# A change to a kernel

A Trainium2 kernel in Tile. Each change is traced through the code before it is run; then its result is given, and at the end why.

## The inputs

From the reference program:

~~~python
D_MODEL = 1024
BATCH = 1
SEQ = 512
DEPTH = 1
N_MEM = 256
D_MIX = D_MODEL
POOL_WIDTH = D_MIX // 2
POOL_WINDOWS = (2, 4, 8, 16)
POOL_GROUPS = len(POOL_WINDOWS)
POOL_GROUP_DIM = POOL_WIDTH // POOL_GROUPS
SGU_WIDTH = D_MIX - POOL_WIDTH
SGU_HEADS = 4
SGU_HEAD_DIM = SGU_WIDTH // SGU_HEADS
CHUNK = 128
D_IN_PROJ = POOL_WIDTH + 2 * SGU_WIDTH
XATTN_HEADS = 4
XATTN_HEAD_DIM = D_MODEL // XATTN_HEADS
D_FF = 2816
CONV_WIDTH = 3
EPS = 1e-6
ATTN_HEADS = 8
HEAD_DIM = 64
ATTN_WIDTH = ATTN_HEADS * HEAD_DIM
CONV_WIDTH_2 = D_MODEL - ATTN_WIDTH
CONV_KERNEL = 31
FFN_KERNEL = 3
BLOCK_Q = 128
IN_WIDTH = 3 * ATTN_WIDTH + 2 * CONV_WIDTH_2
_drawn_inputs = setup_inputs
def setup_inputs(seed=0):
    out = dict(first_inputs(seed))
    for name, value in second_inputs(seed + 1).items():
        if name != "x":
            out[name + "_2"] = value
    return out
def setup_inputs(seed=0):
    import zlib
    import numpy as np
    out = dict(_drawn_inputs(seed))
    spreads = {}
    factors = {'sgu_g': 3.735,
     'sgu_b': 2.856,
     'norm_xattn_g': 8.0,
     'mem_norm_g': 7.955,
     'conv_b': 4.377,
     'norm1_g_2': 5.606,
     'q_norm_g_2': 8.0,
     'k_norm_g_2': 8.0,
     'conv_dw_b_2': 8.0,
     'conv_ln_g_2': 24.484,
     'conv_ln_b_2': 47.431,
     'norm2_g_2': 5.4,
     'ffn_dw_b_2': 31.167,
     'norm_ffn_g': 3.893}
    for name, (base, spread) in spreads.items():
        noise = np.random.default_rng([zlib.crc32(name.encode()), seed]).standard_normal(out[name].shape)
        drawn = base * np.exp(spread * noise) if base else spread * noise
        out[name] = __import__('jax').numpy.asarray(drawn.astype(out[name].dtype))
    for name, factor in factors.items():
        out[name] = (out[name] * factor).astype(out[name].dtype)
    return out
~~~

## The kernel

This version passes the check below.

~~~python
from contextlib import ExitStack, nullcontext
import numpy as np
import concourse.bass as bass
import concourse.tile as tile
from concourse import mybir
from concourse._compat import with_exitstack
from concourse.masks import make_identity
F32 = mybir.dt.float32
F32R = mybir.dt.float32r
I32 = mybir.dt.int32
AF = mybir.ActivationFunctionType
ALU = mybir.AluOpType
AX = mybir.AxisListType
P = 128
T = 512
NT = T // P
D = 1024
KC = D // P
M = 256
NF = 22
PARTS = ((0, 8), (8, 8), (16, 6))
EPS = 1e-6
NTAP = 31
HD = 64
UNIT = 2048
NWARM = 14
NFIRST = 56
PIECES = ((0, 1), (1, 2), (2, 4), (4, 6), (6, 8))
def _plan():
    plan = []
    plan += [("w_in", "sta", (2 * u, 2 * u + 1)) for u in range(2)]
    plan += [("w_in", "mov", (1024, 4 * h)) for h in range(2)]
    plan += [("w_in", "sta", (4 + 2 * u, 5 + 2 * u)) for u in range(2)]
    plan += [("wk", "sta", (2 * u, 2 * u + 1)) for u in range(4)]
    plan += [("w_out", "sta", (2 * u, 2 * u + 1)) for u in range(4)]
    plan += [("wq", "sta", (2 * u, 2 * u + 1)) for u in range(4)]
    plan += [("wv", "mov", (512 * c, 4 * h)) for c in range(2) for h in range(2)]
    plan += [("wo", "sta", (2 * u, 2 * u + 1)) for u in range(4)]
    def ffn(up, down):
        ups = [[(up, "sta", (i, NF + i)) for i in range(f0, f0 + n)] for f0, n in PARTS]
        dns = [[(down, "dwn", (2 * u, f0, n)) for u in range(4)] for f0, n in PARTS]
        return ups[0] + ups[1] + dns[0] + ups[2] + dns[1] + dns[2]
    plan += ffn("w_up", "w_down")
    glu = [[("w_in_2", "sta", (12 + i, 16 + i))] for i in range(4)]
    qkv = [[("w_in_2", "mov", (512 * c, 4 * h)) for h in range(2)] for c in range(3)]
    plan += glu[0] + glu[1] + glu[2] + qkv[1][1:] + glu[3] + qkv[2]
    plan += [("w_out_2", "hlf", (n0, k0)) for k0 in (0, 4) for n0 in (0, 4)]
    plan += ffn("w_up_2", "w_down_2")
    return plan, qkv[0] + qkv[1][:1]
PLAN, EARLY = _plan()
SUMMED = [i for i, p in enumerate(PLAN) if p[0] == "w_in_2"][1:]
SUMMED += [i for i, p in enumerate(PLAN) if p[0] == "w_out_2"][:2]
_SMALL = {}
_n = 0
for _name, _cols in (
    ("g_mix", 8), ("g_x", 8), ("g_mem", 8), ("g_ffn", 8), ("g_fin", 8), ("g_1", 8), ("g_2", 8),
    ("pool_scale", 4), ("sgu_g", 4), ("conv_w", 3 * 44), ("conv_b", 44), ("qg", 1), ("kg", 1),
    ("dw_w", NTAP * 4), ("dw_b", 4), ("ln_g", 4), ("ln_b", 4), ("fdw_w", 3 * NF), ("fdw_b", NF),
    ("inv", 4 * 16),
):
    _SMALL[_name] = (_n, _cols)
    _n += _cols
NSMALL = _n
@with_exitstack
def block_kernel(
    ctx: ExitStack,
    tc: tile.TileContext,
    xT: bass.AP,
    memT: bass.AP,
    wts: bass.AP,
    small: bass.AP,
    sguw: bass.AP,
    sgub: bass.AP,
    poolw: bass.AP,
    outT: bass.AP,
):
    nc = tc.nc
    pe, act, dve, pool, sp = nc.tensor, nc.scalar, nc.vector, nc.gpsimd, nc.sync
    const = ctx.enter_context(tc.tile_pool(name="const", bufs=1))
    slots = ctx.enter_context(tc.tile_pool(name="slots", bufs=1))
    wp = ctx.enter_context(tc.tile_pool(name="wp", bufs=2))
    tp = ctx.enter_context(tc.tile_pool(name="tp", bufs=4))
    psp = ctx.enter_context(tc.tile_pool(name="psp", bufs=3, space=bass.MemoryType.PSUM))
    pss = ctx.enter_context(tc.tile_pool(name="pss", bufs=1, space=bass.MemoryType.PSUM))
    def pair():
        return psp.tile([P, 2, 512], F32, tag="pp", name="pp")
    def single(i=None):
        state["bank"] = 1 - state["bank"] if i is None else i
        tag = f"ps{state['bank']}"
        return pss.tile([P, 512], F32, tag=tag, name=tag)
    def t4():
        return tp.tile([P, 1056], F32, tag="t4", name="t4", bufs=3)
    def t2():
        return tp.tile([P, 512], F32, tag="t2", name="t2", bufs=2)
    def col(n):
        return tp.tile([P, n], F32, tag=f"col{n}", name=f"col{n}", bufs=6 if n == 16 else 8)
    def keep(name, n=4):
        return const.tile([P, n], F32, tag=name, name=name)
    def v3(tl, a, b):
        return tl[:, : a * b].rearrange("p (a b) -> p a b", a=a)
    def mm3(out, wh, wl, xh, xl, start, stop, **kw):
        pe.matmul(out, wh, xh, start=start, stop=False, **kw)
        pe.matmul(out, wh, xl, start=False, stop=False, **kw)
        pe.matmul(out, wl, xh, start=False, stop=stop, **kw)
    def identity(out, in_, scale=1.0, bias=0.0):
        act.activation(out, in_, AF.Identity, scale=scale, bias=bias)
    def copy_split(hi, lo, src):
        act.copy(hi, src)
        return dve.tensor_tensor(lo, src, hi.bitcast(F32), ALU.subtract)
    def dve_split(hi, lo, src):
        dve.tensor_copy(hi, src)
        dve.tensor_tensor(lo, src, hi.bitcast(F32), ALU.subtract)
    def scale_split(hi, lo, src, g):
        act.activation(hi, src, AF.Identity, scale=g)
        dve.scalar_tensor_tensor(lo, src, g, hi.bitcast(F32), ALU.mult, ALU.subtract)
    def over2(ap, n=2):
        return ap.unsqueeze(1).to_broadcast([P, n, ap.shape[-1]])
    def slot(name, dt=F32R, cols=2048):
        return slots.tile([P, cols], dt, tag=name, name=name)
    def part(tl, a, b, at=0):
        return tl[:, at : at + a * b].rearrange("p (a b) -> p a b", a=a)
    class Chunks:
        def __init__(self, tiles, w=T):
            self.n = UNIT // w
            self.tiles = [part(tl, self.n, w) for tl in tiles]
        def __getitem__(self, ix):
            p, k, t = ix
            if isinstance(k, slice):
                i = k.start // self.n
                return self.tiles[i][p, k.start - i * self.n : k.stop - i * self.n, t]
            return self.tiles[k // self.n][p, k % self.n, t]
    def whole(name, dt=F32R):
        return Chunks([slot(name + "0", dt), slot(name + "1", dt)])
    def half(name, a, b, dt=F32R):
        return part(slot(name, dt), a, b)
    state = {"next": 0, "ready": [], "bank": 0}
    def prep(pieces=((0, 8),), before=None, between=None, early=None, slots=None):
        i = state["next"] if early is None else len(PLAN) + early
        if i == len(PLAN) and early is None:
            return
        if early is None:
            state["next"] += 1
        _, kind, place = (PLAN + EARLY)[i]
        n = place[2] * 256 if kind == "dwn" else UNIT
        raw = wp.tile([P, UNIT], F32, tag="raw", name="raw")
        hi = slot(slots[0]) if slots else wp.tile([P, UNIT], F32R, tag="whi", name="whi")
        lo = slot(slots[1]) if slots else wp.tile([P, UNIT], F32R, tag="wlo", name="wlo")
        for a, b in pieces:
            cs = slice(a * n // 8, b * n // 8)
            if before:
                before(a, b)
            sp.dma_start(out=raw[:, cs], in_=wts[i][:, cs])
        for a, b in pieces:
            cs = slice(a * n // 8, b * n // 8)
            if between:
                between(a, b)
            act.copy(hi[:, cs], raw[:, cs])
            if early is None and i in SUMMED:
                act.activation(lo[:, cs], raw[:, cs], AF.Copy, scale=-1.0)
                pool.dma_start(out=lo[:, cs].bitcast(F32), in_=raw[:, cs], accum_op=ALU.add)
            else:
                dve.tensor_tensor(lo[:, cs], raw[:, cs], hi[:, cs].bitcast(F32), ALU.subtract)
        if kind == "hlf":
            views = tuple(w.rearrange("p (k j m) -> p k j m", k=4, j=4) for w in (hi, lo))
        elif kind == "mov":
            views = tuple(w.rearrange("p (k n) -> p k n", k=4) for w in (hi, lo))
        else:
            views = tuple(w[:, :n].rearrange("p (k j m) -> p k j m", j=2, m=P) for w in (hi, lo))
        if early is None:
            state["ready"].append(views)
        return views
    def weights():
        while len(state["ready"]) < 2 and state["next"] < len(PLAN):
            prep()
        return state["ready"].pop(0)
    def sta_unit(xh, xl, nk=KC, apart=False):
        wh, wl = weights()
        pt = [single() for _ in range(2)] if apart else pair()
        order = [(k, j) for j in range(2) for k in range(nk)]
        for k, j in order if apart else sorted(order):
            mm3(pt[j] if apart else pt[:, j, :], wh[:, k, j, :], wl[:, k, j, :], xh[:, k, :],
                xl[:, k, :], k == 0, k == nk - 1)
        return pt
    def mov_stage(xh, xl, nt, early=()):
        pts = [pair() for _ in range((nt + 1) // 2)]
        early = list(early)
        for half in range(2):
            wh, wl = early.pop(0) if early else weights()
            for kk in range(4):
                k = 4 * half + kk
                for t in range(nt):
                    out = pts[t // 2][:, t % 2, :]
                    st = slice(t * P, (t + 1) * P)
                    mm3(out, xh[:, k, st], xl[:, k, st], wh[:, kk, :], wl[:, kk, :],
                        k == 0, k == KC - 1)
        return pts
    sm = const.tile([P, NSMALL], F32, tag="sm", name="sm")
    sp.dma_start(out=sm[:, :NFIRST], in_=small[:, :NFIRST])
    act.preload_act_table_set("gelu_and_others")
    def par(name, i=0, n=1):
        o = _SMALL[name][0] + i
        return sm[:, o : o + n]
    h = whole("A", F32)
    def load_x(a, b):
        sp.dma_start(out=h[:, a:b, :], in_=xT[a * P : b * P, :].rearrange("(c p) t -> p c t", p=P))
    ident = const.tile([P, P], F32, tag="ident", name="ident")
    make_identity(nc, ident)
    ones = const.tile([P, P], F32, tag="ones", name="ones")
    dve.memset(ones, 1.0)
    mhalf = const.tile([P, 32], F32, tag="mhalf", name="mhalf")
    dve.memset(mhalf, -0.5)
    negone = const.tile([P, P], F32R, tag="negone", name="negone")
    dve.tensor_scalar(negone, ones, -1.0, None, ALU.mult)
    negtri = const.tile([P, P], F32R, tag="negtri", name="negtri")
    tri = t2()
    pool.memset(tri[:, :P], -1.0)
    pool.affine_select(out=tri[:, :P], in_=tri[:, :P], compare_op=ALU.is_ge, fill=0.0, base=0,
                       pattern=[[-1, P]], channel_multiplier=1)
    dve.tensor_copy(negtri, tri[:, :P])
    identr = const.tile([P, P], F32R, tag="identr", name="identr")
    dve.tensor_copy(identr, ident)
    warm = single()
    for _ in range(NWARM):
        pe.matmul(warm.rearrange("p (a b) -> p a b", a=4), negone, over2(negone, 4),
                  start=True, stop=True)
    never = const.tile([P, P], F32R, tag="never", name="never")
    nev = t2()
    pool.memset(nev[:, :P], -1.0e30)
    pool.affine_select(out=nev[:, :P], in_=nev[:, :P], compare_op=ALU.is_ge, fill=0.0, base=0,
                       pattern=[[-1, P]], channel_multiplier=1)
    dve.tensor_copy(never, nev[:, :P])
    class Stats:
        def __init__(self, w=T, eng=None):
            self.w, self.n = w, 1024 // w
            self.eng = eng or pool
            self.tiles, self.acc = [], None
        def add(self, src, scale=None, last=False):
            sq = v3(t4(), self.n, self.w)
            if scale is None:
                act.activation(sq, src, AF.Square)
            else:
                for j in range(self.n):
                    act.activation(sq[:, j, :], src[:, j, :], AF.Square, scale=scale(j))
            sq = sq.rearrange("p a t -> p (a t)")
            if self.acc is None:
                acc = tp.tile([P, 512], F32, tag="acc", name="acc", bufs=2)
                self.acc = v3(acc, 512 // self.w, self.w)
                self.eng.tensor_tensor(acc, sq[:, :512], sq[:, 512:], ALU.add)
            else:
                acc = self.acc.rearrange("p a t -> p (a t)")
                self.eng.tensor_tensor(acc, acc, sq[:, :512], ALU.add)
                self.eng.tensor_tensor(acc, acc, sq[:, 512:], ALU.add)
            if last:
                self.tiles = [self.acc]
        def mean(self):
            return mean_col(self.tiles, self.w)
    def mean_col(tiles, w, n=D):
        nt = w // P
        ps = single()
        chunks = [tl[:, j, :] for tl in tiles for j in range(tl.shape[1])]
        for t in range(nt):
            for i, ch in enumerate(chunks):
                pe.matmul(ps[:, t : t + 1], ch[:, t * P : (t + 1) * P], ones[:, 0:1],
                          start=i == 0, stop=i == len(chunks) - 1)
        m = col(4)
        dve.tensor_scalar(m[:, :nt], ps[:, :nt], 1.0 / n, EPS, ALU.mult, ALU.add)
        return m
    def rsqrt(m, n, name=None):
        o = keep(name) if name else col(4)
        pool.tensor_tensor(o[:, :n], m[:, :n], mhalf[:, :n], ALU.pow)
        return o
    def spread(c, w=T):
        nt = w // P
        dg = t2()
        dg3 = v3(dg, nt, P)
        dve.tensor_tensor(dg3, over2(ident, nt), c[:, :nt].unsqueeze(2).to_broadcast([P, nt, P]),
                          ALU.mult)
        ps = single()
        pe.matmul(ps[:, :w], ones, dg[:, :w], start=True, stop=True)
        rb = tp.tile([P, 512], F32, tag="rb", name="rb", bufs=2)
        act.copy(rb[:, :w], ps[:, :w])
        return rb[:, :w]
    xh, xl = whole("B"), whole("C")
    st = Stats(eng=dve)
    def first(a, b):
        for j in range(a, b):
            scale_split(xh[:, j, :], xl[:, j, :], h[:, j, :], par("g_mix", j))
    prep(PIECES, load_x, first)
    sp.dma_start(out=sm[:, NFIRST:], in_=small[:, NFIRST:])
    prep()
    memr = half("D0", KC, M, F32)
    sp.dma_start(out=memr, in_=memT.rearrange("(c p) t -> p c t", p=P))
    gt = slot("G0", F32)
    sgw, plw, sgb = (part(gt, 4, P, 512 * i) for i in range(3))
    sp.dma_start(out=sgw, in_=sguw.rearrange("s (h t) -> s h t", h=4))
    sp.dma_start(out=plw, in_=poolw.rearrange("c (g d) -> c g d", g=4))
    sp.dma_start(out=sgb, in_=sgub.rearrange("o (h t) -> o h t", h=4).to_broadcast([P, 4, P]))
    for c in range(4):
        st.add(h[:, 2 * c : 2 * c + 2, :], last=c == 3)
    dh, dl = half("E0", 4, T), half("E1", 4, T)
    for u in range(2):
        pt = sta_unit(xh, xl)
        if u == 0:
            rc = rsqrt(st.mean(), NT, "rc1")
            rb = spread(rc)
        pp = v3(t4(), 2, 528)
        pool.memset(pp[:, :, :16], 0.0)
        p = pp[:, :, 16:]
        dve.tensor_tensor(p, pt, over2(rb), ALU.mult)
        s = v3(t4(), 2, 528)
        dve.tensor_tensor(s[:, :, 1:], pp[:, :, 1:], pp[:, :, :527], ALU.add)
        sums = {}
        if u == 0:
            sums[0] = s[:, 0, 16:]
            s4 = v3(t4(), 2, 528)
            dve.tensor_tensor(s4[:, 1, 16:], s[:, 1, 16:], s[:, 1, 14:526], ALU.add)
            sums[1] = s4[:, 1, 16:]
        else:
            s4 = v3(t4(), 2, 528)
            dve.tensor_tensor(s4[:, :, 3:], s[:, :, 3:], s[:, :, 1:526], ALU.add)
            dve.tensor_tensor(s[:, :, 7:], s4[:, :, 7:], s4[:, :, 3:524], ALU.add)
            sums[0] = s[:, 0, 16:]
            dve.tensor_tensor(s4[:, 1, 16:], s[:, 1, 16:], s[:, 1, 8:520], ALU.add)
            sums[1] = s4[:, 1, 16:]
        for j in range(2):
            g = 2 * u + j
            hd = col(16)
            dve.tensor_tensor(hd, sums[j][:, 0:16], par("inv", 16 * g, 16), ALU.mult)
            dve.scalar_tensor_tensor(sums[j], sums[j], 0.5 ** (g + 1), p[:, j, :],
                                     ALU.mult, ALU.subtract)
            dve.tensor_tensor(sums[j][:, 0:16], hd, p[:, j, 0:16], ALU.subtract)
            copy_split(dh[:, g, :], dl[:, g, :], sums[j])
    vps = mov_stage(xh, xl, NT)
    vsb = half("F0", NT, 512, F32)
    usb = half("F1", 4, T, F32)
    gr = slot("G1")
    sgh, sgl, plh, pll = (part(gr, 4, P, 512 * i) for i in range(4))
    memst = Stats(M)
    mh, ml = part(slot("H0", F32R, 2176), KC, M), part(slot("H1", F32R, 2176), KC, M)
    pool.affine_select(out=sgw, in_=sgw, compare_op=ALU.is_ge, fill=0.0, base=0,
                       pattern=[[0, 4], [1, P]], channel_multiplier=-1)
    copy_split(sgh, sgl, sgw)
    copy_split(plh, pll, plw)
    for c in range(KC):
        scale_split(mh[:, c, :], ml[:, c, :], memr[:, c, :], par("g_mem", c))
    for c in range(2):
        memst.add(memr[:, 4 * c : 4 * c + 4, :], last=c == 1)
    vnh, vnl = half("D0", NT, 512), half("D1", NT, 512)
    bst = tp.tile([P, NT, 6], F32, tag="bst", name="bst", bufs=1)
    mv = tp.tile([P, NT, 2], F32, tag="mv", name="mv", bufs=1)
    for t in range(NT):
        act.activation(vsb[:, t, :], vps[t // 2][:, t % 2, :], AF.Gelu, scale=rc[:, t : t + 1])
        dve.bn_stats(bst[:, t, :], vsb[:, t, :])
        dve.bn_aggr(mv[:, t, :], bst[:, t, :])
    vr = col(4)
    dve.tensor_scalar(vr, mv[:, :, 1], EPS, None, ALU.add)
    vr = rsqrt(vr, NT)
    for t in range(NT):
        dve.tensor_scalar(vsb[:, t, :], vsb[:, t, :], mv[:, t, 0:1], vr[:, t : t + 1],
                          ALU.subtract, ALU.mult)
        copy_split(vnh[:, t, :], vnl[:, t, :], vsb[:, t, :])
    for u in range(2):
        pt = sta_unit(xh, xl)
        uu = usb[:, 2 * u : 2 * u + 2, :]
        dve.tensor_tensor(uu, pt, over2(rb), ALU.mult)
        act.activation(uu, uu, AF.Gelu)
    rcm = rsqrt(memst.mean(), 2, "rcm")
    rbm = spread(rcm, M)
    yh, yl = whole("B"), whole("C")
    for u in range(2):
        pt = pair()
        for j in range(2):
            g = 2 * u + j
            mm3(pt[:, j, :], plh[:, g, :], pll[:, g, :], dh[:, g, :], dl[:, g, :], True, True)
        for j in range(2):
            g = 2 * u + j
            identity(yh[:, g, :], pt[:, j, :], scale=par("pool_scale", g))
        for j in range(2):
            g = 2 * u + j
            dve.scalar_tensor_tensor(yl[:, g, :], pt[:, j, :], par("pool_scale", g),
                                     yh[:, g, :].bitcast(F32), ALU.mult, ALU.subtract)
    kh, kl = half("E0", KC, M), half("E1", KC, M)
    for q2 in range(2):
        pt = pair()
        pv = pt.rearrange("p a (b m) -> p (a b) m", b=2)
        for u in range(2):
            wh, wl = weights()
            for j in range(2):
                for k in range(KC):
                    mm3(pv[:, 2 * u + j, :], wh[:, k, j, :], wl[:, k, j, :],
                        mh[:, k, :], ml[:, k, :], k == 0, k == KC - 1)
        kt = v3(t4(), 4, M)
        dve.tensor_tensor(kt, pv, over2(rbm, 4), ALU.mult)
        copy_split(kh[:, 4 * q2 : 4 * q2 + 4, :], kl[:, 4 * q2 : 4 * q2 + 4, :], kt)
    for u in range(2):
        pt = pair()
        for j in range(2):
            hh = 2 * u + j
            for n in range(NT):
                vs = slice(hh * P, (hh + 1) * P)
                mm3(pt[:, j, n * P : (n + 1) * P], vnh[:, n, vs], vnl[:, n, vs],
                    sgh[:, hh, :], sgl[:, hh, :], True, True)
        yt = v3(t4(), 2, 512)
        for j in range(2):
            hh = 2 * u + j
            dve.scalar_tensor_tensor(
                yt[:, j, :].rearrange("p (n t) -> p n t", n=NT),
                pt[:, j, :].rearrange("p (n t) -> p n t", n=NT),
                par("sgu_g", hh), over2(sgb[:, hh, :], NT), ALU.mult, ALU.add)
        dve.tensor_tensor(yt, yt, usb[:, 2 * u : 2 * u + 2, :], ALU.mult)
        copy_split(yh[:, 4 + 2 * u : 6 + 2 * u, :], yl[:, 4 + 2 * u : 6 + 2 * u, :], yt)
    def residual(xh, xl, nxt_h, nxt_l, g, nk=KC):
        st = Stats()
        for u in range(4):
            pt = sta_unit(xh, xl, nk)
            hu = h[:, 2 * u : 2 * u + 2, :]
            dve.tensor_tensor(hu, pt, hu, ALU.add)
            for c in (2 * u, 2 * u + 1):
                scale_split(nxt_h[:, c, :], nxt_l[:, c, :], h[:, c, :], par(g, c))
            st.add(hu, last=u == 3)
        return st
    x2h, x2l = whole("F"), whole("G")
    st = residual(yh, yl, x2h, x2l, "g_x")
    qh, ql = whole("B"), whole("C")
    for u in range(4):
        pt = sta_unit(x2h, x2l)
        if u == 0:
            rc = rsqrt(st.mean(), NT)
            rs = keep("rs")
            dve.tensor_scalar(rs, rc, 1.0 / 16.0, None, ALU.mult)
            nrs = keep("nrs")
            dve.tensor_scalar(nrs, rc, -1.0 / 16.0, None, ALU.mult)
        copy_split(qh[:, 2 * u : 2 * u + 2, :], ql[:, 2 * u : 2 * u + 2, :], pt)
    vh, vl = half("D0", 2, D), half("D1", 2, D)
    pth, ptl = whole("F"), whole("G")
    prs = {}
    def scores(t):
        pt = pair()
        sv = pt.rearrange("p a (b m) -> p (a b) m", b=2)
        tt = slice(t * P, (t + 1) * P)
        for hh in range(4):
            for e in range(2):
                c = 2 * hh + e
                mm3(sv[:, hh, :], qh[:, c, tt], ql[:, c, tt], kh[:, c, :], kl[:, c, :],
                    e == 0, e == 1)
        mx = col(4)
        dve.tensor_reduce(mx, sv, AX.X, ALU.max)
        dve.tensor_scalar(mx, mx, nrs[:, t : t + 1], None, ALU.mult)
        pr = v3(t4(), 4, M)
        sums = col(4)
        for hh in range(4):
            act.activation(pr[:, hh, :], sv[:, hh, :], AF.Exp, bias=mx[:, hh : hh + 1],
                           scale=rs[:, t : t + 1], accum_out=sums[:, hh : hh + 1])
        inv = col(4)
        dve.reciprocal(inv, sums)
        dve.tensor_tensor(pr, pr, inv.unsqueeze(2).to_broadcast([P, 4, M]), ALU.mult)
        prs[t] = pr
    vps = {}
    def values(i):
        c, hf = divmod(i, 2)
        if hf == 0:
            vps[c] = [single() for _ in range(2)]
        wh, wl = weights()
        for kk in range(4):
            k = 4 * hf + kk
            for m in range(2):
                ms = slice(m * P, (m + 1) * P)
                mm3(vps[c][m], mh[:, k, ms], ml[:, k, ms], wh[:, kk, :], wl[:, kk, :],
                    k == 0, k == KC - 1)
        if hf == 1:
            cs = slice(512 * c, 512 * c + 512)
            for m in range(2):
                scale_split(vh[:, m, cs], vl[:, m, cs], vps[c][m], rcm[:, m : m + 1])
    def turn_over(t):
        pr = prs.pop(t)
        tt = slice(t * P, (t + 1) * P)
        tr = pair().rearrange("p a (b t) -> p (a b) t", b=4)
        for hh in range(4):
            for m in range(2):
                pe.transpose(tr[:, 2 * hh + m, :], pr[:, hh, m * P : (m + 1) * P], ident)
        for i in (0, 4):
            last = act.copy(pth[:, i : i + 4, tt], tr[:, i : i + 4, :])
        for i in (0, 4):
            dve.tensor_tensor(ptl[:, i : i + 4, tt], tr[:, i : i + 4, :],
                              pth[:, i : i + 4, tt].bitcast(F32), ALU.subtract)
        return last
    scores(0)
    scores(1)
    scores(2)
    values(0)
    turn_over(0)
    scores(3)
    values(1)
    turn_over(1)
    turn_over(2)
    values(2)
    with tc.issue_after(turn_over(3).ins):
        prep()
    values(3)
    oh, ol = whole("B"), whole("C")
    for hh in range(4):
        pt = pair()
        for e in range(2):
            for m in range(2):
                vs = slice((2 * hh + e) * P, (2 * hh + e + 1) * P)
                mm3(pt[:, e, :], vh[:, m, vs], vl[:, m, vs], pth[:, 2 * hh + m, :],
                    ptl[:, 2 * hh + m, :], m == 0, m == 1)
        copy_split(oh[:, 2 * hh : 2 * hh + 2, :], ol[:, 2 * hh : 2 * hh + 2, :], pt)
    x3h, x3l = whole("F"), whole("G")
    st = residual(oh, ol, x3h, x3l, "g_ffn")
    def ffn(xh, xl, st, places, evacuate, finish, meanwhile=(), last=None):
        rb = None
        acts = {}
        def up(i):
            nonlocal rb
            f0, n = PARTS[i]
            ah, al = (whole(s) for s in places[i])
            acts[i] = ah, al
            for c in range(n):
                pt = sta_unit(xh, xl)
                if rb is None:
                    rb = spread(rsqrt(st.mean(), NT))
                prod = t2()
                evacuate(f0 + c, pt, rb, prod)
                copy_split(ah[:, c, :], al[:, c, :], prod)
        def down(i):
            n = PARTS[i][1]
            ah, al = acts[i]
            for u in range(4):
                if i == 2 and u in meanwhile:
                    meanwhile[u]()
                if i == 2 and u == 3 and last:
                    last(sta_unit(ah, al, n, apart=True))
                    return
                pt = sta_unit(ah, al, n)
                hu = h[:, 2 * u : 2 * u + 2, :]
                dve.tensor_tensor(hu, pt, hu, ALU.add)
                if i == 2:
                    finish(u)
        up(0)
        up(1)
        down(0)
        up(2)
        down(1)
        down(2)
    turn = [0]
    ht = [slot("H0", F32, 2176), slot("H1", F32, 2176)]
    def work(n):
        turn[0] = (turn[0] + 1) % 4
        return part(ht[turn[0] // 2], 2, n, 1028 * (turn[0] % 2))
    def taps(dst, hs, w, b):
        identity(dst, hs[:, 2:514], scale=w(2), bias=b)
        for k in (1, 0):
            dve.scalar_tensor_tensor(dst, hs[:, k : k + 512], w(k), dst, ALU.mult, ALU.add)
    def evac1(i, pt, rb, prod):
        hs = work(514)
        pool.memset(hs[:, :, 0:2], 0.0)
        dve.tensor_tensor(hs[:, :, 2:], pt, over2(rb), ALU.mult)
        a = work(512)
        for j in range(2):
            c = i + NF * j
            taps(a[:, j, :], hs[:, j, :], lambda k: par("conv_w", 44 * k + c), par("conv_b", c))
        act.activation(a[:, 0, :], a[:, 0, :], AF.Silu)
        dve.tensor_tensor(prod, a[:, 0, :], a[:, 1, :], ALU.mult)
    fg = keep("fg", 8)
    dve.tensor_tensor(fg, par("g_fin", 0, 8), par("g_1", 0, 8), ALU.mult)
    ph, pl = (None, None)
    st3, st4 = Stats(), Stats()
    def finish1(u):
        nonlocal ph, pl
        if ph is None:
            ph, pl = whole("B"), whole("C")
        hu = h[:, 2 * u : 2 * u + 2, :]
        st3.add(hu, last=u == 3)
        st4.add(hu, scale=lambda j: par("g_fin", 2 * u + j), last=u == 3)
        for c in (2 * u, 2 * u + 1):
            scale_split(ph[:, c, :], pl[:, c, :], h[:, c, :], fg[:, c : c + 1])
    early = []
    def split_early(j):
        early.append(prep(early=j, slots=(("F0", "F1"), ("G0", "G1"), ("E0", "E1"))[j]))
    ffn(x3h, x3l, st, (("D", "E"), ("B", "C"), ("D", "E")), evac1, finish1,
        {j: lambda j=j: split_early(j) for j in range(2)})
    cc = part(ht[0], 4, 544)
    cv = part(ht[1], 4, T)
    pool.memset(cc[:, :, 0:30], 0.0)
    tables = "natural_log_exp_and_others"
    def glu(i):
        pt = sta_unit(ph, pl)
        if i == 0:
            norms()
        ab = v3(t4(), 2, 512)
        dve.tensor_tensor(ab, pt, over2(rb2), ALU.mult)
        sig = act.activation(ab[:, 1, :], ab[:, 1, :], AF.Sigmoid)
        if i == 3:
            with tc.issue_after(sig.ins):
                act.preload_act_table_set(tables)
        return dve.tensor_tensor(cc[:, i, 30:542], ab[:, 0, :], ab[:, 1, :], ALU.mult)
    rb2 = rb3 = None
    def norms():
        nonlocal rb2, rb3
        m3, m4 = st3.mean(), st4.mean()
        r3 = rsqrt(m3, NT, "r3")
        t = col(4)
        dve.tensor_scalar(t, m4, EPS, None, ALU.subtract)
        dve.tensor_tensor(t, t, r3, ALU.mult)
        dve.tensor_tensor(t, t, r3, ALU.mult)
        dve.tensor_scalar(t, t, EPS, None, ALU.add)
        dve.tensor_tensor(rr, rsqrt(t, NT), r3, ALU.mult)
        dve.tensor_tensor(rr2, rr, rr, ALU.mult)
        dve.tensor_scalar(rr2, rr2, 1.0 / HD, None, ALU.mult)
        rb2 = spread(rr)
        rb3 = spread(r3)
    rr, rr2 = keep("rr"), keep("rr2")
    def heads(name, gain, sc, taps, between, early=()):
        gc = col(1)
        dve.tensor_scalar(gc, par(gain), sc, None, ALU.mult)
        ws = list(early) + [weights() for _ in range(2 - len(early))]
        dst = [half(name + "0", 4, T), half(name + "1", 4, T)]
        for t in range(NT):
            ps = single() if t < 2 else pair()[:, 0, :]
            st = slice(t * P, (t + 1) * P)
            for k in range(KC):
                wh, wl = (w[:, k % 4, :] for w in ws[k // 4])
                mm3(ps, ph[:, k, st], pl[:, k, st], wh, wl, k == 0, k == KC - 1)
            qn = norm2[:, t, :]
            heads8 = qn.rearrange("p (b d) -> p b d", d=HD)
            act.activation(qn, ps, AF.Square)
            ms = tp.tile([P, 8], F32, tag="col16", name="col16", bufs=6)
            dve.tensor_reduce(ms, heads8, AX.X, ALU.add)
            pool.tensor_scalar(ms, ms, rr2[:, t : t + 1], EPS, ALU.mult, ALU.add)
            pool.tensor_tensor(ms, ms, mhalf[:, :8], ALU.pow)
            pool.tensor_scalar(ms, ms, rr[:, t : t + 1], None, ALU.mult)
            conv(taps[t], dve.tensor_tensor(heads8, ps.rearrange("p (b d) -> p b d", d=HD),
                                            ms.unsqueeze(2).to_broadcast([P, 8, HD]), ALU.mult))
        between()
        for i in range(2):
            tr = pair().rearrange("p a (b c) -> p (a b) c", b=2)
            for t in range(2):
                for hp in range(4):
                    pe.transpose(tr[:, hp, t * P : (t + 1) * P],
                                 norm2[:, 2 * i + t, hp * P : (hp + 1) * P], ident)
            ts = slice(2 * i * P, (2 * i + 2) * P)
            scale_split(dst[0][:, :, ts], dst[1][:, :, ts], tr, gc)
        return dst
    STEPS = ((2, 3), (1,), (0,))
    WIDE = (384, 384, 512)
    def cols_of(a):
        at = 256 if a == 3 else 0
        return slice(at, at + T - a * P)
    zs = {}
    def sticks(hp, n):
        w = WIDE[n]
        zt = pair()
        z = zt[:, :, :w]
        for i, (ks, qs) in enumerate(((kT[0], qT[0]), (kT[0], qT[1]), (kT[1], qT[0]))):
            for a in STEPS[n]:
                for e in range(2):
                    hs = slice(e * HD, (e + 1) * HD)
                    pe.matmul(z[:, e, cols_of(a)], ks[hs, hp, a * P : (a + 1) * P],
                              qs[hs, hp, a * P :], start=i == 0 and a < 3, stop=False,
                              skip_group_check=True)
        for a in STEPS[n]:
            for e in range(2):
                pe.matmul(z[:, e, cols_of(a)][:, :P], identr, never, start=False, stop=False,
                          skip_group_check=True)
        ex = v3(t4(), 2, w)
        if hp < 2:
            act.activation(ex, z, AF.Abs)
        else:
            dve.tensor_scalar(ex.bitcast(I32), z.bitcast(I32), 0x7FFFFFFF, None,
                              ALU.bitwise_and)
        act.activation(ex, ex, AF.Exp, scale=-1.0)
        act.activation(ex, ex, AF.Ln, bias=1.0)
        dve.scalar_tensor_tensor(ex, z, 0.0, ex, ALU.max, ALU.add)
        zs[hp, n] = z
        return copy_split(*blk(hp, n), ex)
    def breaks(hp, n):
        w = WIDE[n]
        z = zs.pop((hp, n))
        for e in range(2):
            for a in STEPS[n]:
                out = z[:, e, cols_of(a)]
                for b in range(a + 1, 4):
                    for s in blk(hp, 0 if b > 1 else 1):
                        pe.matmul(out[:, (b - a) * P :], negone, s[:, e, cols_of(b)], start=False,
                                  stop=False, skip_group_check=True)
                for i, s in enumerate(blk(hp, n)):
                    pe.matmul(out, negtri, s[:, e, cols_of(a)], start=False, stop=i == 1,
                              skip_group_check=True)
        return act.activation(taken(hp, n), z, AF.Exp)
    def gather(hp):
        o = single(0)
        for n in range(3):
            for a in reversed(STEPS[n]):
                for e in range(2):
                    hs = slice(e * HD, (e + 1) * HD)
                    vs = slice(hp * P + e * HD, hp * P + (e + 1) * HD)
                    pe.matmul(o[hs, a * P :], v2[:, a, vs], taken(hp, n)[:, e, cols_of(a)],
                              start=a == 3, stop=a == 0, skip_group_check=True)
        return copy_split(qT[0][:, hp, :], qT[1][:, hp, :], o)
    TURNS = [0] * 8 + [0, 1] * 22 + [1, 2] * 8 + [2, 3] * 22 + [3] * 8
    done = [0] * 4
    tap = None
    def conv(n, after=None):
        nonlocal tap
        tap = after or tap
        for _ in range(min(n, len(TURNS))):
            i = TURNS.pop(0)
            k = done[i]
            done[i] += 1
            if k == 0:
                identity(cv[:, i, :], cc[:, i, 30:542], scale=par("dw_w", 4 * 30 + i),
                         bias=par("dw_b", i))
            with tc.issue_after(tap.ins) if tap else nullcontext():
                tap = dve.scalar_tensor_tensor(
                    cv[:, i, :], cc[:, i, k : k + 512], par("dw_w", 4 * k + i), cv[:, i, :],
                    ALU.mult, ALU.add)
    norm2 = half("D1", 4, T, F32)
    conv(8, glu(0))
    split_early(2)
    conv(16, glu(1))
    qT = heads("G", "qg", HD ** -0.5, (0, 4, 4, 8), lambda: conv(8, glu(2)), early[:2])
    kT = heads("F", "kg", 1.0, (0, 6, 5, 8), lambda: conv(12, glu(3)), early[2:])
    v2 = half("E0", 4, T, F32)
    stk = {}
    def place(i):
        if i not in stk:
            name = ("D0", "B0", "D1", "C0", "C1", "B1", "E1")[i]
            stk[i] = slot(name, F32R if i < 4 else F32)
        return stk[i]
    def blk(hp, n):
        tl = place((hp % 2, 2, 3)[n])
        return tuple(part(tl, 2, WIDE[n], 2 * WIDE[n] * i) for i in range(2))
    def taken(hp, n):
        at = (0, 1024 * (hp % 2), 768)[n]
        return part(place(6 if n == 1 else 4 + hp % 2), 2, WIDE[n], at)
    cl = None
    ch = []
    marks = []
    def conv_norm():
        nonlocal cl
        mu = single(1)
        for i in range(4):
            mm = pe.matmul(mu, ones, cv[:, i, :], start=i == 0, stop=i == 3)
        marks.append(mm)
        for i in range(4):
            ci = cv[:, i, :]
            dve.scalar_tensor_tensor(ci, mu, -1.0 / 512.0, ci, ALU.mult, ALU.add)
            sq = half_tile(i)
            act.activation(sq, ci, AF.Square)
            if i:
                dve.tensor_tensor(total, total, sq, ALU.add)
            else:
                total = sq
        ps = single(1)
        for t in range(NT):
            mm = pe.matmul(ps[:, t : t + 1], total[:, t * P : (t + 1) * P], ones[:, 0:1],
                           start=True, stop=True)
        marks.append(mm)
        m = col(4)
        dve.tensor_scalar(m, ps[:, :NT], 1.0 / T, EPS, ALU.mult, ALU.add)
        dg = v3(t2(), NT, P)
        dve.tensor_tensor(dg, over2(ident, NT),
                          rsqrt(m, NT).unsqueeze(2).to_broadcast([P, NT, P]), ALU.mult)
        rbc = single(1)
        marks.append(pe.matmul(rbc, ones, dg.rearrange("p a b -> p (a b)"), start=True, stop=True))
        cl = part(slot("H0", F32R, 2176), 4, T)
        for i in range(4):
            ci = cv[:, i, :]
            dve.tensor_tensor(ci, ci, rbc, ALU.mult)
            with tc.issue_after(weighted.ins):
                act.activation(ci, ci, AF.Silu, scale=par("ln_g", i), bias=par("ln_b", i))
            ch.append(half_tile(i, F32R))
            copy_split(ch[i], cl[:, i, :], ci)
    def half_tile(i, dt=F32):
        tag = "t2" if i < 2 else "acc"
        return tp.tile([P, 512], dt, tag=tag, name=tag, bufs=2)
    class Each:
        def __getitem__(self, ix):
            return ch[ix[1]]
    def half_out(u, xh, xl, out, after=None):
        if u % 2 == 0:
            half_out.w = weights()
        wh, wl = half_out.w
        def product(k, j):
            jj = 2 * (u % 2) + j
            mm3(out[j], wh[:, k, jj, :], wl[:, k, jj, :], xh[:, k, :], xl[:, k, :], k == 0, k == 3)
        if after is None:
            for k in range(4):
                for j in range(2):
                    product(k, j)
        else:
            for j in range(2):
                with tc.issue_after(after[j].ins):
                    for k in range(4):
                        product(k, j)
    def attended(u, after=None):
        pt = pair()
        half_out(u, qT[0], qT[1], [pt[:, j, :] for j in range(2)], after)
        hu = h[:, 2 * u : 2 * u + 2, :]
        with tc.issue_after(gathered.ins):
            dve.tensor_tensor(hu, hu, over2(rb3), ALU.mult)
        for j in range(2):
            c = 2 * u + j
            dve.scalar_tensor_tensor(h[:, c, :], h[:, c, :], par("g_fin", c), pt[:, j, :],
                                     ALU.mult, ALU.add)
    def project():
        ws = [weights() for _ in range(2)]
        for t in range(NT):
            st = slice(t * P, (t + 1) * P)
            ps = single()
            for k in range(KC):
                wh, wl = (w[:, k % 4, :] for w in ws[k // 4])
                mm3(ps, ph[:, k, st], pl[:, k, st], wh, wl, k == 0, k == KC - 1)
            identity(v2[:, t, :], ps, scale=rr[:, t : t + 1])
    seq = [(hp, n) for hp in range(4) for n in range(3)]
    conv(10, sticks(*seq[0]))
    conv(14, sticks(*seq[1]))
    project()
    todo = 2
    for i, x in enumerate(seq):
        while todo < len(seq) and todo <= i + 2 and not (x[1] == 2 and seq[todo][1] == 1):
            conv(2, sticks(*seq[todo]))
            todo += 1
        weighted = breaks(*x)
        if x[1] == 2:
            gathered = gather(x[0])
    with tc.issue_after(weighted.ins):
        act.preload_act_table_set("silu_and_others")
    assert not TURNS
    conv_norm()
    after = (None, None, (marks[0], marks[1]), (marks[1], marks[2]))
    for u in range(4):
        attended(u, after[u])
    xh, xl = whole("B"), whole("C")
    st = Stats()
    for u in range(4):
        pt = pair()
        half_out(u, Each(), cl, [pt[:, j, :] for j in range(2)])
        hu = h[:, 2 * u : 2 * u + 2, :]
        dve.tensor_tensor(hu, pt, hu, ALU.add)
        for c in (2 * u, 2 * u + 1):
            scale_split(xh[:, c, :], xl[:, c, :], h[:, c, :], par("g_2", c))
        st.add(hu, last=u == 3)
    ht[0] = slot("H0", F32, 2176)
    def evac2(i, pt, rb, prod):
        hs = work(514)[:, 0, :]
        pool.memset(hs[:, 0:2], 0.0)
        dve.tensor_tensor(hs[:, 2:514], pt[:, 0, :], rb, ALU.mult)
        a = work(512)[:, 0, :]
        taps(a, hs, lambda k: par("fdw_w", NF * k + i), par("fdw_b", i))
        act.activation(a, a, AF.Silu)
        dve.tensor_tensor(prod, pt[:, 1, :], rb, ALU.mult)
        dve.tensor_tensor(prod, prod, a, ALU.mult)
    def finish2(u):
        sp.dma_start(
            out=outT[2 * u * P : (2 * u + 2) * P, :].rearrange("(c p) t -> p c t", p=P),
            in_=h[:, 2 * u : 2 * u + 2, :],
        )
    def last2(pt):
        for j in range(2):
            c = 6 + j
            for q, eng in enumerate((sp, act)):
                cs = slice(q * W2, (q + 1) * W2)
                dve.tensor_tensor(h[:, c, cs], pt[j][:, cs], h[:, c, cs], ALU.add)
                eng.dma_start(out=outT[c * P : (c + 1) * P, cs], in_=h[:, c, cs])
    W2 = T // 2
    ffn(xh, xl, st, (("E", "F"), ("G", "D"), ("E", "F")), evac2, finish2, last=last2)
def _pack(a):
    a = {k: np.asarray(v) for k, v in a.items()}
    f32 = np.float32
    wts = np.zeros((len(PLAN + EARLY), P, UNIT), f32)
    for i, (name, kind, place) in enumerate(PLAN + EARLY):
        w = a[name][0]
        if kind == "mov":
            c0, k0 = place
            u = w[k0 * P : (k0 + 4) * P, c0 : c0 + 512].reshape(4, P, 512).transpose(1, 0, 2)
        elif kind == "hlf":
            n0, k0 = place
            u = w[k0 * P : (k0 + 4) * P, n0 * P : (n0 + 4) * P].reshape(4, P, 512).transpose(1, 0, 2)
        elif kind == "sta":
            u = np.stack([w[:, n * P : (n + 1) * P].reshape(KC, P, P) for n in place], axis=2)
            u = u.transpose(1, 0, 2, 3)
        else:
            n0, f0, n = place
            u = w[f0 * P : (f0 + n) * P, n0 * P : (n0 + 2) * P].reshape(n, P, 2, P).transpose(1, 0, 2, 3)
        u = u.reshape(P, -1)
        wts[i, :, : u.shape[1]] = u
    small = np.zeros((P, NSMALL), f32)
    def put(name, v):
        o, n = _SMALL[name]
        small[:, o : o + n] = v
    def cols(v):
        return np.asarray(v).reshape(-1, P).T
    put("g_mix", cols(a["norm_mix_g"]))
    put("g_x", cols(a["norm_xattn_g"]))
    put("g_mem", cols(a["mem_norm_g"]))
    put("g_ffn", cols(a["norm_ffn_g"]))
    put("g_fin", cols(a["final_norm_g"]))
    put("g_1", cols(a["norm1_g_2"]))
    put("g_2", cols(a["norm2_g_2"]))
    put("pool_scale", cols(a["pool_scale"]))
    put("sgu_g", cols(a["sgu_g"]))
    put("conv_w", cols(a["conv_w"]))
    put("conv_b", cols(a["conv_b"]))
    put("qg", np.tile(a["q_norm_g_2"][0], 2)[:, None])
    put("kg", np.tile(a["k_norm_g_2"][0], 2)[:, None])
    put("dw_w", cols(a["conv_dw_w_2"]))
    put("dw_b", cols(a["conv_dw_b_2"]))
    put("ln_g", cols(a["conv_ln_g_2"]))
    put("ln_b", cols(a["conv_ln_b_2"]))
    put("fdw_w", cols(a["ffn_dw_w_2"]))
    put("fdw_b", cols(a["ffn_dw_b_2"]))
    counts = np.minimum(np.arange(16)[None] + 1, 2 ** (np.arange(4)[:, None] + 1))
    put("inv", (1.0 / counts).astype(f32).reshape(1, 64))
    return {
        "xT": np.ascontiguousarray(a["x"][0].T),
        "memT": np.ascontiguousarray(a["mem"][0].T),
        "wts": wts,
        "small": small,
        "sguw": np.ascontiguousarray(a["sgu_w"][0].transpose(2, 0, 1).reshape(P, 4 * P)),
        "sgub": np.ascontiguousarray(a["sgu_b"][0].reshape(1, 4 * P)),
        "poolw": np.ascontiguousarray(a["pool_w"][0].transpose(1, 0, 2).reshape(P, 4 * P)),
    }
def kernel(**inputs):
    import concourse.bacc as _bacc
    import concourse.tile as _tile
    from concourse.bass_utils import run_bass_kernel_spmd as _run
    nc = _bacc.Bacc("TRN2", target_bir_lowering=False, num_devices=1)
    arrays, args = {}, []
    for name, a in _pack(inputs).items():
        arrays[f"in_{name}"] = a
        args.append(nc.dram_tensor(f"in_{name}", a.shape, mybir.dt.from_np(a.dtype), kind="ExternalInput").ap())
    args.append(nc.dram_tensor("out_0", (D, T), F32, kind="ExternalOutput").ap())
    with _tile.TileContext(nc, schedule_with_timeline_sim=True) as tc:
        block_kernel(tc, *args)
    res = _run(nc, [arrays], core_ids=[0])
    return np.ascontiguousarray(res.results[0]["out_0"].T).reshape(1, T, D)
~~~

## The check

Each version is built for the chip and then run in the instruction-level simulator with its race detector on. The run must end, and the outputs must be finite and agree with the reference within bounds. A version can fail by a data race, a semaphore race, a deadlock, NaN or inf, wrong values, a read of memory that it has not written, or a refusal by the build. The simulator fills memory that was never written with NaN and refuses most reads of bytes that still belong to an earlier tile. Tile gives a tile its slot at its first write; tiles of one tag take their slots in the order in which the code first writes them, while other ready work may be reordered; a deadlock over slots is found when the kernel is built.

## Change 1, to the kernel above

~~~diff
--- before.py
+++ after.py
@@ -642,28 +642,32 @@
             ts = slice(2 * i * P, (2 * i + 2) * P)
             scale_split(dst[0][:, :, ts], dst[1][:, :, ts], tr, gc)
         return dst
-    STEPS = ((2, 3), (1,), (0,))
-    WIDE = (384, 384, 512)
+    STEPS = ((2,), (1, 3), (0,))
+    STEP_OF = (2, 1, 0, 1)
+    WIDE = (256, 512, 512)
     def cols_of(a):
-        at = 256 if a == 3 else 0
+        at = 384 if a == 3 else 0
         return slice(at, at + T - a * P)
     zs = {}
     def sticks(hp, n):
         w = WIDE[n]
-        zt = pair()
-        z = zt[:, :, :w]
-        for i, (ks, qs) in enumerate(((kT[0], qT[0]), (kT[0], qT[1]), (kT[1], qT[0]))):
+        z = pair() if n else single(1).rearrange("p (e c) -> p e c", e=2)
+        def logits(es):
+            for i, (ks, qs) in enumerate(((kT[0], qT[0]), (kT[0], qT[1]), (kT[1], qT[0]))):
+                for a in STEPS[n]:
+                    for e in es:
+                        hs = slice(e * HD, (e + 1) * HD)
+                        first = i == 0 and a < 3 and (n > 0 or e == 0)
+                        pe.matmul(z[:, e, cols_of(a)], ks[hs, hp, a * P : (a + 1) * P],
+                                  qs[hs, hp, a * P :], start=first, stop=False,
+                                  skip_group_check=True)
             for a in STEPS[n]:
-                for e in range(2):
-                    hs = slice(e * HD, (e + 1) * HD)
-                    pe.matmul(z[:, e, cols_of(a)], ks[hs, hp, a * P : (a + 1) * P],
-                              qs[hs, hp, a * P :], start=i == 0 and a < 3, stop=False,
+                for e in es:
+                    pe.matmul(z[:, e, cols_of(a)][:, :P], identr, never, start=False, stop=False,
                               skip_group_check=True)
-        for a in STEPS[n]:
-            for e in range(2):
-                pe.matmul(z[:, e, cols_of(a)][:, :P], identr, never, start=False, stop=False,
-                          skip_group_check=True)
-        ex = v3(t4(), 2, w)
+        for es in ((0, 1),) if n else ((0,), (1,)):
+            logits(es)
+        ex = v3(t4() if n else t2(), 2, w)
         if hp < 2:
             act.activation(ex, z, AF.Abs)
         else:
@@ -681,7 +685,7 @@
             for a in STEPS[n]:
                 out = z[:, e, cols_of(a)]
                 for b in range(a + 1, 4):
-                    for s in blk(hp, 0 if b > 1 else 1):
+                    for s in blk(hp, STEP_OF[b]):
                         pe.matmul(out[:, (b - a) * P :], negone, s[:, e, cols_of(b)], start=False,
                                   stop=False, skip_group_check=True)
                 for i, s in enumerate(blk(hp, n)):
@@ -690,13 +694,13 @@
         return act.activation(taken(hp, n), z, AF.Exp)
     def gather(hp):
         o = single(0)
-        for n in range(3):
-            for a in reversed(STEPS[n]):
-                for e in range(2):
-                    hs = slice(e * HD, (e + 1) * HD)
-                    vs = slice(hp * P + e * HD, hp * P + (e + 1) * HD)
-                    pe.matmul(o[hs, a * P :], v2[:, a, vs], taken(hp, n)[:, e, cols_of(a)],
-                              start=a == 3, stop=a == 0, skip_group_check=True)
+        for a in (2, 3, 1, 0):
+            for e in range(2):
+                hs = slice(e * HD, (e + 1) * HD)
+                vs = slice(hp * P + e * HD, hp * P + (e + 1) * HD)
+                pe.matmul(o[hs, a * P :], v2[:, a, vs],
+                          taken(hp, STEP_OF[a])[:, e, cols_of(a)],
+                          start=a == 2, stop=a == 0, skip_group_check=True)
         return copy_split(qT[0][:, hp, :], qT[1][:, hp, :], o)
     TURNS = [0] * 8 + [0, 1] * 22 + [1, 2] * 8 + [2, 3] * 22 + [3] * 8
     done = [0] * 4
@@ -725,15 +729,16 @@
     stk = {}
     def place(i):
         if i not in stk:
-            name = ("D0", "B0", "D1", "C0", "C1", "B1", "E1")[i]
-            stk[i] = slot(name, F32R if i < 4 else F32)
+            name = ("C0", "D1", "B0", "D0", "B1", "C1", "E1")[i]
+            stk[i] = slot(name, F32R if i < 5 else F32)
         return stk[i]
     def blk(hp, n):
-        tl = place((hp % 2, 2, 3)[n])
-        return tuple(part(tl, 2, WIDE[n], 2 * WIDE[n] * i) for i in range(2))
+        tl = place((0, 1 + hp % 2, 3 + hp % 2)[n])
+        at = 0 if n else 1024 * (hp % 2)
+        return tuple(part(tl, 2, WIDE[n], at + 2 * WIDE[n] * i) for i in range(2))
     def taken(hp, n):
-        at = (0, 1024 * (hp % 2), 768)[n]
-        return part(place(6 if n == 1 else 4 + hp % 2), 2, WIDE[n], at)
+        at = (512 * (hp % 2), 1024 * (hp % 2), 1024)[n]
+        return part(place(6 if n == 1 else 5), 2, WIDE[n], at)
     cl = None
     ch = []
     marks = []
@@ -814,13 +819,14 @@
                 mm3(ps, ph[:, k, st], pl[:, k, st], wh, wl, k == 0, k == KC - 1)
             identity(v2[:, t, :], ps, scale=rr[:, t : t + 1])
     seq = [(hp, n) for hp in range(4) for n in range(3)]
-    conv(10, sticks(*seq[0]))
-    conv(14, sticks(*seq[1]))
+    pre = [(hp, n) for hp in range(4) for n in (1, 2, 0)]
+    conv(10, sticks(*pre[0]))
+    conv(14, sticks(*pre[1]))
     project()
     todo = 2
     for i, x in enumerate(seq):
-        while todo < len(seq) and todo <= i + 2 and not (x[1] == 2 and seq[todo][1] == 1):
-            conv(2, sticks(*seq[todo]))
+        while todo < len(pre) and todo <= i + 3:
+            conv(2, sticks(*pre[todo]))
             todo += 1
         weighted = breaks(*x)
         if x[1] == 2:
~~~

### Trace

1. Hunks in order.
- `STEPS`, `STEP_OF`, `WIDE`, `cols_of`: key blocks regroup as (2), (1,3), (0); block 3 sits at columns 384:512.
- `sticks`: step 0 takes `single(1)` (tag `ps1`) viewed [P,2,256], heads issued one after the other, `ex` from `t2`.
- `breaks`: the source step comes from `STEP_OF[b]`.
- `gather`: order (2,3,1,0), `start=a == 2`, bank `ps0`.
- `place`, `blk`, `taken`: new slots C0, D1, B0, D0, B1, C1, E1 and new offsets.
- Main loop: `sticks` follows `pre`, up to `todo <= i + 3`.

2. Shapes. `cols_of` gives 2: 0:256, 1: 0:384, 3: 384:512, 0: 0:512. All fit `WIDE`. `v3(t2(), 2, 256)` is 512 columns, the whole tile. `blk(hp,0)` spans 1024·(hp%2) plus two halves of 512 in C0. `blk(hp,1)` and `blk(hp,2)` fill 2048 columns of D1/B0 and D0/B1. `taken` step 0 is C1 0:512 or 512:1024, step 2 is C1 1024:2048 for every hp, step 1 is E1 halves. Nothing exceeds 2048. `blk` tiles are places 0 to 4, all F32R, matching `i < 5`.

3. Program order of the loop (S sticks, B breaks, G gather). `pre` = (0,1),(0,2),(0,0),(1,1),(1,2),(1,0),...
- Before: S01, S02, `project()`.
- i=0: todo 2,3: S00, S11; then B00.
- i=1: S12; B01. i=2: S10; B02; G0.
- i=3: S21; B10. i=4: S22; B11. i=5: S20; B12; G1.
- i=6: S31; B20. i=7: S32; B21. i=8: S30; B22; G2. Then B30, B31, B32, G3.
Every B finds its key in `zs`. Ten in-loop `sticks` calls give ten `conv(2)`, as `seq[2:]` did, so `assert not TURNS` holds.

4. Are the first-written slots free at S01 and S02, which precede `project()` reading `ph`, `pl` (B, C)? S01 writes place 1 = D1, last held by `norm2`, whose last readers are the transposes in `heads`. S02 writes place 3 = D0, whose FFN activations are long consumed. C0 is first written at S00, B0 at S11, B1 at S12, C1 at B00, all after `project()` in the code. E1 held `early[2]`, consumed by the second `heads`. No slot waits on a later reader.

5. Are `pp` slots (`bufs=3`) enough? A `z` pair lives from its S to the `Exp` in its B, and step 0 uses no pair.
- S01 slot 1, S02 slot 2, S11 slot 3 (i=0).
- i=1: S12 asks for a fourth pair while (0,1), (0,2), (1,1) are all live. B01, which frees one, is written after S12.
A suspicion of deadlock opens. Does B01 depend on S12? B01 reads `blk(0,2)`? With n=1: a=1 reads b=2 (`blk(0,0)`, C0 0:1024), b=3 (`blk(0,1)`, D1) and its own `blk(0,1)`; a=3 reads D1. It writes `z` of (0,1) and `taken(0,1)` in E1. None of that is touched by S12, which writes B1 and its own pair. Tags touched by B01: only E1's first write. Tile may reorder ready work, so B01 can run first and free a pair. S12's tags are `pp`, `t4` and B1, and B01 first-writes none of them.

6. The same question on later trips.
- i=3: live before S21: (0,1) and (0,2) were freed at i=1,2, leaving (1,1), (1,2); S21 is the third.
- i=4: S22 is the fourth, needs B11. B11 reads `blk(1,0)` (S10), `blk(1,1)` in B0, writes E1 1024:2048. S22 writes D0, read by B02, already issued. Independent again.
- i=7: S32 needs B21, which reads C0 0:1024 (S20) and D1 (S21). Independent.
The `conv(2, sticks(...))` chain: the tap is issued after the DVE op that `copy_split` returns. Taps after S12 wait on S12, but B01 has only PE matmuls and an ACT `Exp`, none on the tap chain. No cycle through `pp`.

7. Bank `ps1` (`bufs=1`). `project()` alternates `single()` four times; each is freed by its `identity`. S00 follows. S10 needs (0,0) freed by B00 (i=0, earlier). S20 at i=5 after B10 at i=3; S30 at i=8 after B20 at i=6. `conv_norm`'s `single(1)` comes after B30. In the loop `ps0` serves `gather` only. `t2` (`bufs=2`): `ex` is freed by its `copy_split`; no long-lived `t2` tile exists until `conv_norm`.

8. Are buffers overwritten before their readers? These are single tiles, so accesses follow code order.
- D1 = `blk(0,1)` read by B00, B01, B02 (b=1,3); rewritten by S21 at i=3, after B02.
- B0: readers to B12 (i=5); S31 at i=6.
- D0: B02 (i=2); S22 at i=4. B1: B12 (i=5); S32 at i=7.
- C0 0:1024: readers B00, B01, B02; S20 at i=5. C0 1024:2048: B12 at i=5; S30 at i=8.
- `taken`: C1 1024:2048 written by B02, read by G0, rewritten by B12 at i=5. The others alternate by parity.
Each reader also has its writer earlier: B00 needs S01 and S00, B02 needs all three. Every write-after-read lands in order.

9. Written-bits in step 0. One bank holds e=0 at columns 0:256 and e=1 at 256:512, 128 partitions. `first` is true only for i=0, e=0. That clears the bank's bits; e=1's first matmul finds clear bits and overwrites. The Trainium skill, "PSUM — Partial Sum Buffer", gives this idiom for groups on disjoint columns. Step 1: per bank, a=1 starts, a=3 writes 384:512 on cleared bits. `gather`: a=2 with start clears per half of the partitions (quadrants 0-1 for e=0, 2-3 for e=1), writes 256:512; a=3 adds on 384:512; a=1 overwrites 128:256 and adds on 256:512; a=0 overwrites 0:128. The sums are right.

10. Row tiles in step 0. `hs = slice(e * HD, (e + 1) * HD)` puts the operands of e=0 on partitions 0:64 and e=1 on 64:128, so different row tiles. Before the change each e had its own bank `z[:, e]`. Now both write bank `ps1`, all four quadrants. The same skill page states that different row tiles may not access one bank at the same time, that software must synchronise them, and that it raises the collision error even on hardware with a few columns. What stands between them? Order on PE: three e=0 matmuls (rows 0:64), then `pe.matmul(z[:, 0, ...][:, :P], identr, never)` over all 128 rows, then three e=1 matmuls (rows 64:128). The Trainium skill, "TensorE: Matmul & The Clock Gate", states that matmuls start and end in program order and overlap across distinct row groups. The full-row matmul occupies the row groups of both neighbours, so e=1 cannot overlap e=0 across it, provided it is issued between them. It overlaps the e=0 writes at columns 0:128, so it follows them. The e=1 writes at 256:512 share no byte with either; their place after it rests on same-bank tracking within the tile, which gives queue order, not a semaphore. No wait on completion of e=0 exists in the printed lines. Whether the race detector accepts an intervening full-row matmul as ordering, the Trainium skill does not say.

11. Weighing. Shapes, slots, written-bits and values close in steps 2 to 9. The fourth `pp` request at S12 closes only through reordering, which step 5 shows to be free of cycles, so a deadlock is possible but not expected. The remaining risk is the pair of row-tile writes into `ps1` at S00. The line offered against it is `for es in ((0, 1),) if n else ((0,), (1,))`, which puts the 128-row mask matmul between the two groups; with in-order start and no overlap across shared row groups, the two writes are separated. The forecast is a pass, with a PSUM bank conflict as the likeliest failure and a slot deadlock second.

Verdict before the run: it passes the check (chance of passing: 52 in 100).

### Result

The version failed with a data race.

~~~text
PsumBankConflict: PSUM bank conflict (core 0): PE WRITE(ps1_5228) and the earlier PE WRITE(ps1_5228) both use PSUM bank 6, partitions 0-31, and nothing orders them: the earlier instruction is PE instruction #3567 and engine PE is only synchronized with PE instructions through #3540. PSUM collision: two Tensor Engine matmuls from different row tiles (stationary operands at SBUF partitions 0 and 64, tiling mode 64x128) write the same PSUM bank quadrant (partitions 0-127 and 0-127) without ordering. The PE array runs different row tiles of one tiling mode concurrently; on trn2 this is NRT error 1004 (PSUM_COLLISION) at 4 or more fp32 columns per matmul and silently wrong sums at 1-2 columns.
Prior Instruction I-5231 :  PE Matmult out=[dt.float32@ps1_5228_set:[[512, 128], [1, 256]]] in=[dt.float32r@G0_4552_set+256:[[2048, 64], [1, 256]], dt.float32r@F1_4798_set+256:[[2048, 64], [1, 128]]] start_tensor_calc=False stop_tensor_calc=False tile_size=(64, 128) tile_position=(0, 0) 
Current Instruction I-5233 :  PE Matmult out=[dt.float32@ps1_5228_set+256:[[512, 128], [1, 256]]] in=[dt.float32r@G0_4552_set+131328:[[2048, 64], [1, 256]], dt.float32r@F0_4797_set+131328:[[2048, 64], [1, 128]]] start_tensor_calc=False stop_tensor_calc=False tile_size=(64, 128) tile_position=(64, 0) 
~~~

## Trying a fix

Step 10 names the collision: I-5231 (e=0, `kT[1]`, rows 0) and I-5233 (e=1, `kT[0]`, rows 64) share bank 6; the mask matmul between them is no wait, PE being synchronized only through #3540. The e=1 write needs a completion wait; another engine reading e=0's half first supplies it.

~~~diff
--- before.py
+++ after.py
@@ -666,12 +666,14 @@
                     pe.matmul(z[:, e, cols_of(a)][:, :P], identr, never, start=False, stop=False,
                               skip_group_check=True)
+        ex = v3(t4() if n else t2(), 2, w)
         for es in ((0, 1),) if n else ((0,), (1,)):
             logits(es)
-        ex = v3(t4() if n else t2(), 2, w)
-        if hp < 2:
-            act.activation(ex, z, AF.Abs)
-        else:
-            dve.tensor_scalar(ex.bitcast(I32), z.bitcast(I32), 0x7FFFFFFF, None,
-                              ALU.bitwise_and)
+            part_e = slice(es[0], es[-1] + 1)
+            exe, ze = ex[:, part_e, :], z[:, part_e, :]
+            if hp < 2:
+                act.activation(exe, ze, AF.Abs)
+            else:
+                dve.tensor_scalar(exe.bitcast(I32), ze.bitcast(I32), 0x7FFFFFFF, None,
+                                  ALU.bitwise_and)
         act.activation(ex, ex, AF.Exp, scale=-1.0)
         act.activation(ex, ex, AF.Ln, bias=1.0)
~~~

In step 0 the absolute value of e=0 now waits for its mask matmul, and Tile's same-bank tracking between engines makes the first e=1 matmul wait for that read. This orders the row tiles through completion. The read leaves the written-bits alone, so e=1 still overwrites. The risks are that Tile tracks disjoint columns without a wait, or that the fourth `pp` request deadlocks; both look small. Chance of passing: 82 in 100.

The patched version passed the check.

The pass confirms that e=1's first matmul into `ps1` is now ordered after e=0's, through the `AF.Abs` or `ALU.bitwise_and` read, and that the fourth `pp` request builds; the patched version was not run on a chip. The patch cures the fault. The first e=1 matmul of step 0 now waits for that read, and so for the e=0 matmuls before it. Steps 1 and 2 keep one bank per head, so they need no mending.

## Why change 1 failed

The deciding rule comes from the Trainium skill, "PSUM — Partial Sum Buffer": different row tiles may not write one bank at once, and software must synchronise them. The check asks for that order as a wait on completion; queue order and a matmul issued in between do not count.

Before the change, `z[:, e]` of a `pair()` gave each head its own bank. Such a collision gives status 1004 on trn2; whether the full-row matmul would keep these two apart on a chip was not run.

The trace in hindsight. Step 10 found the exact pair and noted "No wait on completion of e=0 exists in the printed lines", yet argued that "e=1 cannot overlap e=0 across" the 128-row mask matmul, and step 11 let that inference close the case. The tensor page that it cites speaks of weight loads overlapping when the row group differs, and of matmuls that start and end in order; that order is no wait on completion. Within one tile, Tile gives two TensorE instructions queue order only.

To carry over. When a change packs matmul outputs into one PSUM bank, check the start partitions of their stationary operands: two row tiles of one tiling mode writing one bank quadrant need separate banks, or a semaphore wait or an explicit drain between them, and queue order or a matmul issued between them does not satisfy the check. A read of the bank by another engine between the two writes makes Tile supply that semaphore.
